# A change to a kernel

A Trainium2 kernel in Tile. Each change is traced through the code before it is run; then its result is given, and at the end why.

## The inputs

From the reference program:

~~~python
D_MODEL = 1024
BATCH = 1
SEQ = 512
DEPTH = 1
GRID_W = 64
CTX_LEN = 256
CTX_CHUNK = 64
N_MOD = 6
EPS = 1e-6
HG_HEADS = 8
HG_HEAD_K = 128
HG_HEAD_V = D_MODEL // HG_HEADS
HG_KEY = HG_HEADS * HG_HEAD_K
HG_VAL = HG_HEADS * HG_HEAD_V
GLA_HEADS = 4
GLA_KEY = D_MODEL // 2
GLA_VAL = D_MODEL
GLA_HEAD_K = GLA_KEY // GLA_HEADS
GLA_HEAD_V = GLA_VAL // GLA_HEADS
GLA_GATE_RANK = 16
GLA_GATE_NORMALIZER = 16.0
IN_SIZES = (HG_KEY, HG_KEY, HG_KEY, HG_VAL, HG_VAL,
            GLA_KEY, GLA_KEY, GLA_VAL, GLA_VAL, GLA_GATE_RANK, GLA_GATE_RANK,
            D_MODEL, D_MODEL)
D_IN = 3 * HG_KEY + 2 * HG_VAL + 2 * GLA_KEY + 2 * GLA_VAL + 2 * GLA_GATE_RANK + 2 * D_MODEL
PEER_HEADS = 8
PEER_N_KEYS = 128
PEER_EXPERTS = PEER_N_KEYS * PEER_N_KEYS
PEER_QUERY_DIM = 256
PEER_SUB_DIM = PEER_QUERY_DIM // 2
PEER_TOPK = 16
PEER_BLOCK = 128
DEPTH_2 = 2
HA = 4
DA = 64
HB = 8
NOPE_B = 64
ROPE_B = 32
V_B = 64
Q_RANK = 256
KV_RANK = 128
HC = 8
KVC = 2
G_C = HC // KVC
def setup_inputs(seed=0):
    out = dict(first_inputs(seed))
    for name, value in second_inputs(seed + 1).items():
        if name != "x":
            out[name + "_2"] = value
    return out
def setup_inputs(seed=0):
    import zlib
    import numpy as np
    out = dict(_drawn_inputs(seed))
    spreads = {}
    factors = {'ctx': 3.703,
     'c_ctx': 5.358,
     'ada_b': 3.591,
     'hgrn_norm_g': 4.377,
     'gla_gk_w': 3.103,
     'gla_gk_b': 8.0,
     'gla_norm_g': 5.253,
     'norm_ffn_g': 8.0,
     'peer_wq': 3.518,
     'peer_k1': 3.608,
     'peer_k2': 3.591,
     'peer_u': 3.932,
     'peer_v': 3.519,
     'g_norm1_2': 8.0,
     'g_diff_2': 8.0,
     'g_cq_2': 8.0,
     'g_ckv_2': 8.0,
     'sink_2': 8.0,
     'b_gate_2': 8.0,
     'g_norm2_2': 6.61,
     'conv_b_2': 7.085,
     'g_final_2': 2.835}
    for name, (base, spread) in spreads.items():
        noise = np.random.default_rng([zlib.crc32(name.encode()), seed]).standard_normal(out[name].shape)
        drawn = base * np.exp(spread * noise) if base else spread * noise
        out[name] = jnp.asarray(drawn.astype(out[name].dtype))
    for name, factor in factors.items():
        out[name] = (out[name] * factor).astype(out[name].dtype)
    return out
~~~

## The kernel

This version passes the check below. Parts that the changes do not touch are left out, as marked.

~~~python
import math
from contextlib import ExitStack
import numpy as np
import concourse.bass as bass
import concourse.tile as tile
from concourse import mybir
from concourse.bass import IndirectOffsetOnAxis
F32 = mybir.dt.float32
F16 = mybir.dt.float16
F32R = mybir.dt.float32r
I32 = mybir.dt.int32
U32 = mybir.dt.uint32
AF = mybir.ActivationFunctionType
OP = mybir.AluOpType
AX = mybir.AxisListType
PSUM = bass.MemoryType.PSUM
DRAM = bass.MemoryType.DRAM
P = 128
D = 1024
T = 512
C = 256
N2 = T + C
KT = D // P
# ... lines 24 to 26 left out
NCH = 8
# ... lines 28 to 33 left out
NS = 64
DT = T - NS
NSL = 64
# ... lines 37 to 47 left out
    at = 0
# ... lines 49 to 63 left out
def body(tc, I, O, dbg=None):
    nc = tc.nc
    V, S, TE, G, SP = nc.vector, nc.scalar, nc.tensor, nc.gpsimd, nc.sync
    es = ExitStack()
    def pool(name, bufs=1, space=None, side=None, ctx=es):
        kw = {}
        if space is not None:
            kw["space"] = space
        if side is not None:
            kw["side"] = side
        return ctx.enter_context(tc.tile_pool(name=name, bufs=bufs, reuse_waits="tile", **kw))
# ... lines 75 to 78 left out
    wts = pool("wts")
    sm = pool("sm")
# ... lines 81 to 87 left out
        at = VEC[name][0] + i
# ... lines 89 to 101 left out
    def getw(src, n=1024, F=1024):
        raw = wts.tile([P, 1024], F32, tag="wr", name="wr", bufs=NWR)
        SP.dma_start(raw[:, :F], src)
        hi = wts.tile([P, 1024], F32R, tag="wh", name="wh", bufs=3)
        lo = wts.tile([P, 1024], F32R, tag="wl", name="wl", bufs=3)
# ... lines 107 to 111 left out
    def mm3(ps, ah, al, bh, bl, start, stop):
        TE.matmul(ps, ah, bh, start=start, stop=False)
        TE.matmul(ps, ah, bl, start=False, stop=False)
        TE.matmul(ps, al, bh, start=False, stop=stop)
    def mm_tiles(tiles, uu):
        for k in range(KT):
            for ps, wh, wl in tiles:
                mm3(ps, wh[:, k], wl[:, k], uu[:, 0, k], uu[:, 1, k], k == 0, k == KT - 1)
    def newton(y, v, n):
        t = sm.tile([P, 24], F32, tag="rs_n", name="rs_n", bufs=3)[:, :n]
        V.tensor_tensor(t, y, y, op=OP.mult)
        V.scalar_tensor_tensor(t, t, -0.5, v, op0=OP.mult, op1=OP.mult)
        V.scalar_tensor_tensor(y, t, 1.5, y, op0=OP.add, op1=OP.mult)
    def rsqrt(dst, v, n):
        t = sm.tile([P, 24], F32, tag="rs_t", name="rs_t", bufs=2)[:, :n]
        V.tensor_scalar(t.bitcast(I32), v.bitcast(I32), 1, None, op0=OP.logical_shift_right)
        V.tensor_scalar(dst.bitcast(I32), t.bitcast(I32), -1.0, float(0x5F3759DF), op0=OP.mult, op1=OP.add)
# ... lines 129 to 131 left out
        return sm.tile([P, 16], F32, tag=tag, name=tag, bufs=4)[:, :n]
    def tables():
        return tc.keep_in_program_order(S.preload_act_table_set(LN_EXP)).ins
    def power(dst, src, scale=1.0, bias=None, after=None):
        with tc.issue_after(after) if after is not None else ExitStack():
            S.activation(dst, src, AF.Ln, scale=scale, bias=0.0 if bias is None else bias)
            return S.activation(dst, dst, AF.Exp, scale=-0.5).ins
    def sum_rows(sq, mm, tag):
        ps = mm.tile([P, 512], F32, tag=tag, name="rs_R")[:, :sq.shape[-1]]
        TE.matmul(ps, ones, sq, start=True, stop=True)
        return ps
    class Stat:
        def __init__(self, np_, tag, n):
            self.np, self.tag, self.n, self.acc = np_, tag, n, None
        def add(self, x, scale=1.0, pin=False):
            keep = tc.keep_in_program_order if pin else (lambda i: i)
# ... lines 148 to 153 left out
        def tile(self):
            return self.np.tile([P, self.n], F32, tag=self.tag + "q", name="rR", bufs=1)
        def sums(self, mm, tag):
            return sum_rows(self.acc, mm, tag)
        def rms(self, mm, tag):
            R = self.tile()
            t = tables()
            power(R, self.sums(mm, tag), 1.0 / D, eps, t)
            return R
    def norm_r(src, n_tok, mm, wk, tag="mm"):
# ... lines 164 to 166 left out
        return st.rms(mm, tag)
# ... lines 168 to 176 left out
        V.tensor_scalar(t, x, ZMIN, None, op0=OP.max)
# ... lines 178 to 188 left out
    mod1 = cst.tile([P, 6, 8, 2], F32, name="mod1")
    mod2 = [cst.tile([P, 6, 8, 2], F32, name=f"mod2_{l}") for l in range(2)]
    ada_todo = [(I["adaT"], ("ada_b", 0), mod1, i, 16, (0,)) for i in range(32)]
# ... lines 192 to 196 left out
    def ada_step(wk, rows, n=1):
        for _ in range(min(n, len(ada_todo))):
            src, bias, dst, i, i0, which = ada_todo.pop()
            raw = wts.tile([P, 1024], F32, tag="wr", name="wa", bufs=NWR)
            SP.dma_start(raw, src[i])
            j, k = (i + i0) // 8, (i + i0) % 8
            for w in which:
                if k == 0:
                    ada_cols[w] = sm.tile([P, 8], F32, tag=f"ac{w}", name="ac", bufs=2)
                junk = wk.tile([P, 1024], mybir.dt.bfloat16, tag="aj", name="aj", bufs=1)
                V.scalar_tensor_tensor(junk, raw, 1.0, rows[w], op0=OP.mult, op1=OP.mult,
                                       accum_out=ada_cols[w][:, k:k + 1])
# ... lines 209 to 214 left out
        V.tensor_scalar(e, t, ZMIN, None, op0=OP.max)
# ... lines 216 to 218 left out
        V.tensor_tensor(t, t, e, op=OP.mult)
# ... lines 220 to 233 left out
    with ExitStack() as e1:
        er = ExitStack()
        mm = pool("mm1", 3, PSUM, ctx=e1)
        ops_ = pool("o1", 2, PSUM, ctx=er)
        gps = pool("g1", 3, PSUM, ctx=er)
        hp = pool("h1", ctx=e1)
        H = hp.tile([P, 2, KT, T], F32R, name="H")
        mz = pool("mz", ctx=e1)
        md = pool("md", 1, DRAM, ctx=e1).tile([16, P, T], F32, name="md")
        ew = ExitStack()
        hp = pool("h1b", ctx=ew)
        HC = hp.tile([P, 2, KT, C], F32R, name="HC")
        with ExitStack() as e2:
            xp = pool("xin", side="right", ctx=e2)
# ... lines 248 to 254 left out
            def put(j, k, src, w=slice(0, 2)):
# ... lines 256 to 258 left out
                else:
                    V.tensor_scalar(mod1[:, 0, k, w], src, cv("ada_b", k), None, op0=OP.add)
# ... lines 261 to 270 left out
            def ada_dve(raw, j, k, w):
                junk = wa0.tile([P, 1024], mybir.dt.bfloat16, tag="aj", name="aj", bufs=1)
                col = acol[w][:, j, k:k + 1]
                V.scalar_tensor_tensor(junk, raw, 1.0, rows1[w], op0=OP.mult, op1=OP.mult, accum_out=col)
                if w == 0:
                    put(j, k, col, slice(0, 1))
            def put_ctx():
                for j in range(2):
# ... lines 279 to 285 left out
                    else:
                        V.tensor_tensor(mod1[:, 0, sl, 1], col, b, op=OP.add)
            def apply(w, k, src, R, hh):
                t = xp.tile([P, 512], F32, tag="nt", name="nt", bufs=3)[:, :R.shape[-1]]
                V.scalar_tensor_tensor(t, src[:, k], A1[:, k, w:w + 1], R, op0=OP.mult, op1=OP.mult)
                B = mod1[:, 0, k, w:w + 1]
# ... lines 292 to 319 left out
            for k in range(KT):
                for m in range(4):
                    sl = slice(m * P, (m + 1) * P)
                    wh, wl = wv_[k // 4]
                    mm3(pv_[m // 2][:, m % 2 * 256:m % 2 * 256 + 256], H[:, 0, k, sl], H[:, 1, k, sl],
                        wh[:, k % 4], wl[:, k % 4], k == 0 and m % 2 == 0, k == KT - 1 and m % 2 == 1)
                for (wh, wl), ps in zip(wf_, pf_):
                    mm3(ps, wh[:, k], wl[:, k], H[:, 0, k], H[:, 1, k], k == 0, k == KT - 1)
# ... lines 328 to 338 left out
        wk = pool("wk1", ctx=er)
# ... lines 340 to 344 left out
        ps = gps.tile([P, 512], F32, tag="g", name="lps")[:, :4]
# ... lines 346 to 361 left out
        def proj(n_ctx=True, lat=True):
            done = first.pop(0) if first else None
            wh, wl = done[0] if done else getw1(P)
# ... lines 365 to 367 left out
            elif lat:
                ps = mm.tile([P, 512], F32, tag="mm", name="pj")
                mm_tiles([(ps, wh, wl)], H)
                out.append(ps)
            if n_ctx:
                pc = mm.tile([P, 512], F32, tag="mm", name="pjc")[:, :C]
                mm_tiles([(pc, wh, wl)], HC)
                out.append(pc)
            return out
        def proj_v():
# ... lines 378 to 381 left out
            for (hh, nt, dst) in ((H, 4, vl), (HC, 2, vc)):
                for m in range(0, nt, 2):
                    if done and hh is H:
                        ps = done[1][m // 2]
                    else:
                        ps = mm.tile([P, 512], F32, tag="mm", name="pv")
                        for r in range(2):
                            sl = slice((m + r) * P, (m + r + 1) * P)
                            for k in range(KT):
                                wh, wl = ws[k // 4]
                                mm3(ps[:, r * 256:r * 256 + 256], hh[:, 0, k, sl], hh[:, 1, k, sl],
                                    wh[:, k % 4], wl[:, k % 4], k == 0, k == KT - 1)
# ... lines 394 to 436 left out
        def gla_dir(d, lg, sc, kf, q, v, vc, v0, dv, o, first, last):
# ... lines 438 to 495 left out
            for i0 in range(0, NCH, 2):
                j = i0 // 2 % per
                if j == 0:
                    U = [gps.tile([P, 512], F32, tag="g", name="U") for _ in range(2)]
                us = [(i, order[i], U[i % 2][:, j * dv:(j + 1) * dv]) for i in (i0, i0 + 1) if i < NCH - 1]
                for i, c, u in us:
                    TE.matmul(u, kr[c % 2][:, c // 2], v[:, c // 2, v0:v0 + dv], start=True, stop=True)
                for i, c, u in us:
# ... lines 504 to 508 left out
        def head_out(o, gate, gcol, yh):
# ... lines 510 to 512 left out
            for m in range(4):
                junk = wk.tile([P, 256], mybir.dt.bfloat16, tag="hj", name="hj", bufs=1)[:, :dv]
                S.activation(junk, o[m // per][:, m % per * dv:(m % per + 1) * dv], AF.Square, accum_out=ss[:, m:m + 1])
# ... lines 516 to 554 left out
        er.close()
        er = ExitStack()
        ops_ = pool("o1g", 2, PSUM, ctx=er)
        gps = pool("g1g", 3, PSUM, ctx=er)
        wk = pool("wk1g", ctx=er)
# ... lines 560 to 566 left out
        for hh, at, n in ((H, 0, T), (HC, T, C)):
            ps = mm.tile([P, 512], F32, tag="mm", name="grp")[:32, :n]
            for k in range(KT):
                mm3(ps, gwh[:, 0, k], gwh[:, 1, k], hh[:, 0, k], hh[:, 1, k], k == 0, k == KT - 1)
            S.copy(gr[:, at:at + n], ps)
        for h in range(4):
# ... lines 573 to 576 left out
            for d in range(2):
                y_ = wk.tile([P, N2], F32, tag=KL[0], name="gz", bufs=KL[1])
                for at, n in ((0, T), (T, C)):
                    ps = mm.tile([P, 512], F32, tag="mm", name="gkp")[:, :n]
# ... lines 581 to 600 left out
        er.close()
        ew.close()
        mb = pool("mm1b", 5, PSUM, ctx=e1)
        Y = pool("Y1", ctx=e1).tile([P, 2, KT, T], F32R, name="Y")
        ey = ExitStack()
        wk = pool("wk1b", ctx=ey)
# ... lines 607 to 622 left out
        for n in range(KT):
            acc = []
            ada_step(wk, row1, 4)
            for br in range(2):
                wh, wl = getw1(P)
                s_ = wk.tile([P, T], F32, tag="mg", name="mg", bufs=4)
                SP.dma_start(s_, md[2 * n + br])
                ps = mb.tile([P, 512], F32, tag="mm", name="br")
                for k in range(KT):
                    mm3(ps, wh[:, k], wl[:, k], yh[:, 0, br * 8 + k], yh[:, 1, br * 8 + k], k == 0, k == KT - 1)
# ... lines 633 to 636 left out
        ey.close()
        ehx = ExitStack()
        X = pool("xp", side="right", ctx=ehx).tile([P, KT, T], F32, name="X")
        SP.dma_start(X, I["xT"])
        spp = pool("spp", side="right", ctx=ehx)
        en = ExitStack()
        nv = pool("nv1", side="right", ctx=en)
        st = Stat(nv, "x", T)
        for n in range(KT):
            wh, wl = getw1(P)
            ps = mb.tile([P, 512], F32, tag="mm", name="wo")
            for k in range(KT):
                mm3(ps, wh[:, k], wl[:, k], Y[:, 0, k], Y[:, 1, k], k == 0, k == KT - 1)
            V.scalar_tensor_tensor(X[:, n], ps, mod1[:, 2, n, 0:1], X[:, n], op0=OP.mult, op1=OP.add)
            st.add(X[:, n])
    dump("x1", X)
    if dbg and dbg.get("stop") == 1:
        en.close()
        ehx.close()
        es.close()
        return
    Gd = pool("gd", 1, DRAM).tile([DT // TB, P, P * TB], F32, name="Gd")
    geld = pool("geld", 1, DRAM).tile([16, P, 8, DT], F32, name="geld")
    sidx = spp.tile([P, NSL], I32, name="sidx")
    sgate = spp.tile([P, NSL], F32, name="sgate")
    sdot = spp.tile([P, NSL], F32, name="sdot")
# ... lines 663 to 665 left out
    def fetch(wk, table, n, bufs):
        t = wk.tile([P, 1024], F32, tag="ut", name="ut", bufs=bufs)
        G.indirect_dma_start(t, None, table, IndirectOffsetOnAxis(ap=sidx[:, n:n + 1], axis=0))
        return t
    NUT = 4
    with ExitStack() as e1:
        mm = pool("mm2", 5, PSUM, ctx=e1)
        gps = pool("g2", 3, PSUM, ctx=e1)
        wk = wk2 = pool("wk2", ctx=e1)
        hp = pool("h2", ctx=e1)
        gl = pool("gl2", ctx=e1)
        H = hp.tile([P, 2, KT, T], F32R, name="H2")
        preu = [getw(I["peer_u"][i], P) for i in range(NPRE)]
        A = modA(None, "norm_ffn_g", 0, mod1, 4, 0, "A2")
        norm_apply(X, st.rms(gps, "g"), A, mod1[:, 3, :, 0], H, nv)
        en.close()
        wk = wk2
        rp = pool("rp2", side="right", ctx=e1)
# ... lines 684 to 689 left out
        hb = wk.tile([P, 4, T], F16, name="hb")
        iob = wk.tile([P, P, 4], F16, name="iob")
        hrow = rp.tile([P, 1024], F32, name="hrow")
        V.tensor_copy(iob, iota[:, :, None].to_broadcast([P, P, 4]))
        rows = {}
        for (i, j) in RANKS:
            rows[i] = rows.get(i, 0) + 1
        def top16(v_, i_, src, n):
            s2 = wk.tile([P, P], F32, tag="s2", name="s2", bufs=2)[:, :n]
            V.max(v_[:, 0:8], src)
            V.max_index(i_[:, 0:8], v_[:, 0:8], src)
            V.match_replace(s2, v_[:, 0:8], src, -3.0e38)
            V.max(v_[:, 8:16], s2)
            V.max_index(i_[:, 8:16], v_[:, 8:16], s2)
        def router():
            for h in range(8):
                vs, xs = [], []
                for half in range(2):
                    wh, wl = getw(I["wq"][h * 2 + half], P)
                    ps = mm.tile([P, 512], F32, tag="mm", name="pq")
                    for k in range(KT):
                        mm3(ps, wh[:, k], wl[:, k], H[:, 0, k], H[:, 1, k], k == 0, k == KT - 1)
                    q = wk.tile([P, T], F32, tag="q", name="q", bufs=2)
                    S.copy(q, ps)
                    yield 1.2
                    ps = gps.tile([P, 512], F32, tag="g", name="ps")
                    for m in range(4):
                        TE.matmul(ps[:, m * P:(m + 1) * P], q[:, m * P:(m + 1) * P], kk[:, half], start=True, stop=True)
                    s_ = wk.tile([P, 4, P], F32, tag="s", name="s", bufs=2)
                    S.copy(s_.rearrange("p a b -> p (a b)"), ps)
                    v_ = wk.tile([P, 4, 16], F32, tag="v", name="v", bufs=4)
                    i_ = wk.tile([P, 4, 16], U32, tag="i", name="i", bufs=4)
                    for m in range(4):
                        top16(v_[:, m], i_[:, m], s_[:, m], P)
                        if m == 1:
                            yield 3.3
                    x_ = wk.tile([P, 4, 16], F32, tag="x", name="x", bufs=4)
                    if half == 0:
                        V.tensor_scalar(x_, i_, 128.0, None, op0=OP.mult)
                    else:
                        V.tensor_copy(x_, i_)
                    vs.append(v_)
                    xs.append(x_)
                    yield 3.5
                cand = wk.tile([P, 2, 4, NCAND], F32, tag="cand", name="cand", bufs=1)
                for w, src in enumerate((vs, xs)):
                    at = 0
                    for i in range(8):
                        n = rows[i]
                        V.tensor_tensor(cand[:, w, :, at:at + n], src[0][:, :, i:i + 1].to_broadcast([P, 4, n]),
                                        src[1][:, :, 0:n], op=OP.add)
                        at += n
                    V.tensor_tensor(cand[:, w, :, at:at + 8], src[0][:, :, 8:16],
                                    src[1][:, :, 0:1].to_broadcast([P, 4, 8]), op=OP.add)
                    yield 1.6
                tv = wk.tile([P, 4, 16], F32, tag="tv", name="tv", bufs=2)
                ti = wk.tile([P, 4, 16], U32, tag="ti", name="ti", bufs=2)
                for m in range(4):
                    top16(tv[:, m], ti[:, m], cand[:, 0, m], NCAND)
                    if m == 1:
                        yield 2.4
                V.tensor_tensor(gall[:, :, h], tv, tv[:, :, 0:1].to_broadcast([P, 4, 16]), op=OP.subtract)
                tf = wk.tile([P, 4, 16], F32, tag="tf", name="tf", bufs=2)
                V.tensor_copy(tf, ti)
                yield 2.8
                for hf in range(4):
                    eq = wk.tile([P, 16, NCAND], F32, tag="eq", name="eq", bufs=1)
                    V.tensor_tensor(eq, iota[:, None, :NCAND].to_broadcast([P, 16, NCAND]),
                                    tf[:, hf, :, None].to_broadcast([P, 16, NCAND]), op=OP.is_equal)
                    V.tensor_tensor(eq, eq, cand[:, 1, hf, None, :].to_broadcast([P, 16, NCAND]), op=OP.mult)
                    V.tensor_reduce(eall[:, hf, h * 16:(h + 1) * 16], eq, axis=AX.X, op=OP.add)
                    yield 3.0
                own(sidx[:, h * 8:h * 8 + 8], eall[:, 3, h * 16:h * 16 + 16].rearrange("p (s i) -> p s i", s=2))
                ready[0] += 8
            S.activation(gall, gall, AF.Exp)
            gs = wk.tile([P, 4, 8], F32, name="gs")
            V.tensor_reduce(gs, gall, axis=AX.X, op=OP.add)
            V.reciprocal(gs, gs)
            for m in range(4):
                V.tensor_tensor(gall[:, m], gall[:, m], gs[:, m, :, None].to_broadcast([P, 8, 16]), op=OP.mult)
            own(sgate.rearrange("p (h i) -> p h i", i=8), gall[:, 3].rearrange("p h (s i) -> p s h i", s=2))
            ei = wk.tile([P, 4, P], F32, tag="s", name="ei", bufs=2).bitcast(I32)
            V.tensor_copy(ei, eall)
            ab = wk.tile([P, 2, 4, P], I32, tag="ut", name="ab", bufs=NUT)
            V.tensor_scalar(ab[:, 0], ei, 7, None, op0=OP.logical_shift_right)
            V.tensor_scalar(ab[:, 1], ei, 127, None, op0=OP.bitwise_and)
            abf = wk.tile([P, 2, 4, P], F32, tag="ut", name="abf", bufs=NUT)
            V.tensor_copy(abf, ab)
            yield 4.0
            for w, src in enumerate((abf[:, 0], abf[:, 1], gall.rearrange("p m h i -> p m (h i)"))):
                tp = gps.tile([P, 512], F32, tag="g", name="tpg")
                for m in range(4):
                    TE.transpose(tp[:, m * P:(m + 1) * P], src[:, m], ident)
                S.activation(abg, tp, AF.Copy, scale=2.0 ** 15) if w == 2 else S.copy(hb[:, w], tp)
            S.copy(hb[:, 2], abg)
            V.tensor_tensor(hb[:, 3], abg, hb[:, 2], op=OP.subtract)
            yield 0.7
            for tb in range(DT // TB):
                stg = wk.tile([P, P, TB], F32, tag="stg", name="stg", bufs=2)
                for t4 in range(TB // 4):
                    t = tb * TB + t4 * 4
                    oh = wk.tile([P, 4, P, 4], F16, tag="oh", name="oh", bufs=2)
                    for i in (0, 2):
                        V.tensor_tensor(oh[:, i:i + 2], (oh[:, 0] if i else iob)[:, None].to_broadcast([P, 2, P, 4]),
                                        hb[:, i:i + 2, None, t:t + 4].to_broadcast([P, 2, P, 4]),
                                        op=OP.mult if i else OP.is_equal)
                    ps = gps.tile([P, 512], F32, tag="g", name="pg").rearrange("p (t a) -> p t a", t=4)
                    for j in range(4):
                        for i in range(2):
                            TE.matmul(ps[:, j], oh[:, 1, :, j], oh[:, 2 + i, :, j], start=i == 0, stop=i == 1)
                    S.activation(stg[:, :, t4 * 4:t4 * 4 + 4], ps.rearrange("p t a -> p a t"), AF.Copy, scale=2.0 ** -15)
                    yield 1.4
                SP.dma_start(Gd[tb], stg.rearrange("p a t -> p (a t)"))
        def own_dots():
            hf = wk.tile([P, KT, 2, NS], F32, tag="oh", name="hf", bufs=2)
            V.tensor_tensor(hf, r32(H[:, 0, :, None, DT:]).to_broadcast([P, KT, 2, NS]),
                            r32(H[:, 1, :, None, DT:]).to_broadcast([P, KT, 2, NS]), op=OP.add)
            for i in range(2):
                ps = gps.tile([P, 512], F32, tag="g", name="tph2")
                for k in range(4):
                    TE.transpose(ps[:, k * P:(k + 1) * P], hf[:, 4 * i + k].rearrange("p s t -> p (s t)"), ident)
                S.copy(hrow[:, i * 512:i * 512 + 512], ps)
            yield 1.2
            us, LAG = [], 3
            for n in range(NSL + LAG):
                if n < NSL:
# ... lines 816 to 823 stand in the diff
        lane, mine = router(), own_dots()
        WORK = 8 * 36.2 + 4.7 + 1.4 * DT / 4 + 1.3 * NSL
        spent = n_own = 0.0
        Hd = H[:, :, :, :DT]
        first = [(mm.tile([P, 512], F32, tag="mm", name="pu")[:, :DT], *w) for w in preu]
        mm_tiles(first, Hd)
        for a in range(P):
            if first:
                ps = first.pop(0)[0]
            else:
                wh, wl = getw(I["peer_u"][a], P)
                ps = mm.tile([P, 512], F32, tag="mm", name="pu")[:, :DT]
                mm_tiles([(ps, wh, wl)], Hd)
            t = gl.tile([P, DT], F32, tag="gel", name="gel", bufs=4)
            S.activation(t, ps, AF.Gelu)
            SP.dma_start(geld[a // GA, :, a % GA], t)
            if a % 8 in (1, 4, 6):
                ada_step(wk, rows2)
            while spent < WORK * min(1.0, (a + 1) / 122.0):
                c = next(lane, None)
                m = None
                if n_own == 0 or (n_own <= ready[0] and n_own < (NSL + 1) * (spent - 60.0) / (WORK - 90.0)):
                    m = next(mine, None)
                    n_own += 1
                if c is None and m is None:
                    m = next(mine, None)
                    n_own += 1
                    if m is None:
                        break
                spent += (c or 0.0) + (m or 0.0)
        for _ in lane:
            pass
        for _ in mine:
            pass
        S.activation(sdot, sdot, AF.Gelu)
        V.tensor_tensor(sgate, sgate, sdot, op=OP.mult)
    hd = pool("hd", 1, DRAM).tile([KT, P, T], F32, name="hd")
    hcd = pool("hcd", 1, DRAM).tile([KT, P, C], F32, name="hcd")
    gd2 = pool("gd2", 1, DRAM).tile([24, P, N2], F32, name="gd2")
    ehc = ExitStack()
    HC = pool("hcp", side="right", ctx=ehc).tile([P, KT, C], F32, name="HC")
# ... lines 865 to 871 stand in the diff
    maskr = cs2.tile([P, 3, P], F32R, name="maskr")
    S.copy(maskr[:, 0], ident)
    S.copy(maskr[:, 1], ca[:, CA["wprev"]:CA["wprev"] + 128])
    S.copy(maskr[:, 2], ca[:, CA["wnext"]:CA["wnext"] + 128])
    def mod_ctx(l, HC, RC, wk):
        eu = ExitStack()
        UC = pool(f"uc{l}", ctx=eu).tile([P, 2, KT, C], F32R, name=f"UC{l}")
        def fill():
            A = modA(None, "g_norm1", l * 8, mod2[l], 1, 1, f"An{l}1")
            norm_apply(HC, RC(), A, mod2[l][:, 0, :, 1], UC, wk)
# ... lines 882 to 888 stand in the diff
        LAG = 3
        vs, n_own = [], 0
        for g in range(NG):
            W = []
            GL = 4
            for a0 in range(0, GA, GL):
                gt = wk.tile([P, DT // TB, GL, TB], F32, tag="gt", name="gt", bufs=2)
                at = (g * GA + a0) * TB
                G.dma_start(gt.rearrange("p t a x -> p t (a x)"),
                             Gd[:, :, at:at + GL * TB].rearrange("t b x -> b t x"))
                ge = wk.tile([P, GL, DT], F32, tag="ge", name="ge", bufs=3)
                G.dma_start(ge, geld[g, :, a0:a0 + GL])
                for a in range(GL):
                    t3 = ge[:, a].rearrange("p (t x) -> p t x", x=TB)
                    V.tensor_tensor(t3, t3, gt[:, :, a], op=OP.mult)
# ... lines 904 to 924 stand in the diff
                        yps = mm.tile([P, 512], F32, tag="mm", name="yps")
                        for k in range(4):
                            TE.transpose(yps[:, k * P:(k + 1) * P], ys[:, (j + k) * P:(j + k + 1) * P], ident)
                    for i in range(2):
                        at = j % 4 * P + i * NS
                        V.scalar_tensor_tensor(X[:, j, DT:], yps[:, at:at + NS], mod1[:, 5, j, 0:1], X[:, j, DT:],
# ... lines 931 to 937 stand in the diff
                    st2.add(X[:, j], cv("final_g", j))
    assert len(ada_todo) == 48
    dump("x2", X)
    if dbg and dbg.get("stop") == 2:
        ehx.close()
        es.close()
        return
    pre2 = []
    def mod_lat(l, eu, HX, RX, GX, wk):
        pre2.extend(getw(I[f"w2_{l}"][i], P) for i in range(3))
        U = pool(f"u{l}", ctx=eu).tile([P, 2, KT, T], F32R, name=f"U{l}")
        A = modA(None, "g_norm1", l * 8, mod2[l], 1, 0, f"An{l}0")
        if GX is not None:
            V.tensor_tensor(A, A, GX, op=OP.mult)
        norm_apply(HX, RX(), A, mod2[l][:, 0, :, 0], U, wk)
        return U
    sums = []
    def r_first():
        sums.extend(st.sums(nps, "n") for st in (st1, st2))
        R = st2.tile()
        t = tables()
        V.tensor_scalar(R, sums[0], EPS / D, EPS * EPS, op0=OP.mult, op1=OP.add)
        V.scalar_tensor_tensor(R, sums[1], 1.0 / D, R, op0=OP.mult, op1=OP.add)
        power(R, R, after=t)
        return R
    U = mod_lat(0, eu, X, r_first, cv("final_g", 0, 8), nv)
    R = st1.tile()
    power(R, sums[0], 1.0 / D, eps)
    for k in range(KT):
        V.scalar_tensor_tensor(X[:, k], X[:, k], cv("final_g", k), R, op0=OP.mult, op1=OP.mult)
        SP.dma_start(hd[k], X[:, k])
        SP.dma_start(hcd[k], HC[:, k])
    dump("x3", X)
    en.close()
    HX = X
    for l in range(2):
        ctxq = l == 0
        NQ = N2 if ctxq else T
        QO = C if ctxq else 0
        wn = [0]
        w2 = I[f"w2_{l}"]
        def next2():
            wn[0] += 1
            return pre2.pop(0) if pre2 else w2[wn[0] - 1]
        M2 = mod2[l]
        ehc.close()
        ehx.close()
        yd = pool(f"yd{l}", 1, DRAM).tile([3, 4, P, NQ], F32, name=f"yd{l}")
        ea = ExitStack()
        tps = pool(f"tp5{l}", 1, PSUM, ctx=ea)
        ops_ = pool(f"op{l}", 1, PSUM, ctx=ea)
        mm = pool(f"mm5{l}", 2, PSUM, ctx=ea)
        sps = pool(f"sp{l}", 2, PSUM, ctx=ea)
        wk = pool(f"wk6{l}", side="right", ctx=ea)
        NP, NV = (9, 6) if ctxq else (11, 7)
        qnd = pool(f"qnd{l}", 1, DRAM, ctx=ea).tile([4, P, 2, NQ], F32R, name=f"qnd{l}")
        qrd = pool(f"qrd{l}", 1, DRAM, ctx=ea).tile([2, P, 2, NQ], F32R, name=f"qrd{l}")
        knd = pool(f"knd{l}", 1, DRAM, ctx=ea).tile([4, P, 2, N2], F32R, name=f"knd{l}")
        krd = pool(f"krd{l}", 1, DRAM, ctx=ea).tile([32, 2, N2], F32R, name=f"krd{l}")
        vbd = pool(f"vbd{l}", 1, DRAM, ctx=ea).tile([6, P, 512], F32, name=f"vbd{l}")
        kcd = pool(f"kcd{l}", 1, DRAM, ctx=ea).tile([P, 2, N2], F32R, name=f"kcd{l}")
        qcd = pool(f"qcd{l}", 1, DRAM, ctx=ea).tile([4, 2, P, NQ], F32R, name=f"qcd{l}")
        vcd = pool(f"vcd{l}", 1, DRAM, ctx=ea).tile([P, 6, P], F32, name=f"vcd{l}")
        def projT(src, lat=True, ctx=True, M=P, F=1024):
            wh, wl = src if isinstance(src, tuple) else getw(src, M, F)
            out = []
            for on, uu, n in ((lat, U, T), (ctx, UC, C)):
                if on:
                    ps = mm.tile([P, 512], F32, tag="mm", name="pj2")[:M, :n]
                    for k in range(KT):
                        mm3(ps, wh[:, k], wl[:, k], uu[:, 0, k], uu[:, 1, k], k == 0, k == KT - 1)
                    out.append(ps)
            return out
        def rope(dst, src, rows, n_tab):
            sh = wk.tile([P, T], F32, tag="rp", name="sh", bufs=1)[rows]
            V.stream_shuffle(sh, src, [i ^ 16 for i in range(32)])
            V.tensor_tensor(sh, sh, cb[rows, n_tab + 1], op=OP.mult)
            V.tensor_tensor(dst, src, cb[rows, n_tab], op=OP.mult)
            V.tensor_tensor(dst, dst, sh, op=OP.add)
        full = slice(0, P)
# ... lines 1018 to 1045 left out
        def softmax(sp, nk, sink=None):
            mn = small("mx")
            V.tensor_reduce(mn, sp[:, :nk], axis=AX.X, op=OP.min)
# ... lines 1049 to 1052 left out
            S.activation(pt[:, :nk], sp[:, :nk], AF.Exp, scale=-1.0, bias=mn, accum_out=z)
# ... lines 1054 to 1103 left out
        em = ExitStack()
        spans = ([(0, C)] if ctxq else []) + [(QO, T)]
        ckv = kslot("ckv")
        pps = [sps.tile([P, 1024], F32, tag="sp", name="pj2") for _ in range(2)] + [mm.tile([P, 512], F32, tag="mm", name="pj2")]
        ws = [next2() for _ in range(3)]
        cps = [pps[0][:, T:N2], pps[1][:, T:N2]]
        if ctxq:
            cps.append(mm.tile([P, 512], F32, tag="mm", name="pj2")[:, :C])
# ... lines 1112 to 1126 left out
        for hf in range(2):
            ws = [getw(next2(), 256) for _ in range(2)]
            for uu, nt, o0 in ((UC, 2, 0), (U, 4, 2)):
                for m in range(nt):
                    ps = mm.tile([P, 512], F32, tag="mm", name="pr2")[:, :256]
                    sl = slice(m * P, (m + 1) * P)
                    for k in range(KT):
                        wh, wl = ws[k // 4]
                        mm3(ps, uu[:, 0, k, sl], uu[:, 1, k, sl], wh[:, k % 4], wl[:, k % 4], k == 0, k == KT - 1)
                    S.copy(va[o0 + m][:, hf * 256:hf * 256 + 256], ps)
        wv = getw(I["ukv_v"][l], 512, 512)
        for m in range(6):
# ... lines 1139 to 1142 left out
            mm3(ps, ckv[:, 0, sl], ckv[:, 1, sl], wv[0], wv[1], True, True)
# ... lines 1144 to 1147 left out
        for t_ in range(4):
            st_ = [ptile("kb_s", F32R) for _ in range(2)]
            ps = sps.tile([P, 1024], F32, tag="sp", name="pkb")
            for a0, n in ((0, 512), (512, 256)):
                mm3(ps[:, a0:a0 + n], ukh[:, t_ * P:t_ * P + P], ukl[:, t_ * P:t_ * P + P], ckv[:, 0, a0:a0 + n],
# ... lines 1153 to 1156 left out
        for t_ in range(6):
# ... lines 1158 to 1160 left out
            for a0 in range(0, NQ, 512):
                a1 = min(NQ, a0 + 512)
                for k in range(2):
                    i = (t_ % 3) * 2 + k
                    mm3(ps[:, a0:a1], uqs[0][:, i], uqs[1][:, i], qn_[k][0][:, a0:a1], qn_[k][1][:, a0:a1], k == 0, k == 1)
# ... lines 1166 to 1222 left out
        def prep_c(i):
# ... lines 1224 to 1227 left out
            elif i == 5:
                vt = evac(projT(w2[20]), C, tag="th")
                st_ = wk.tile([P, N2], F32, tag="th", name="vc_s", bufs=TB2["th"])
                for c0, n in ((0, 512), (512, 256)):
                    tp = mm.tile([P, 512], F32, tag="mm", name="tpv")[:, :n]
# ... lines 1233 to 1256 left out
        def attn_b(h, Q, K):
            for q0, nq, nkt in groups:
                nk = nkt * P
                ws = []
                for m in range(nq):
                    sp = sps.tile([P, 1024], F32, tag="sp", name="spb")
                    for c0 in range(0, nk, 512):
                        c1 = min(nk, c0 + 512)
                        sl = slice(q0 + m * P, q0 + (m + 1) * P)
                        mm3(sp[:, c0:c1], Q[0:96, 0, sl], Q[0:96, 1, sl], K[0:96, 0, c0:c1], K[0:96, 1, c0:c1], True, True)
# ... lines 1267 to 1309 left out
        for bi, (q0, m) in enumerate(blocks):
# ... lines 1311 to 1314 left out
            for g in range(2):
                ws = []
                for r in range(4):
# ... lines 1318 to 1332 left out
                    i_ = g * 4 + r
                    p_, rz = softmax(sp, nk, (cv("sink", l * 8 + i_), nsink[:, i_:i_ + 1]))
# ... lines 1335 to 1345 left out
        eu.close()
        yp = pool(f"y{l}", ctx=em)
        acc = yp.tile([P, KT, NQ], F32, name=f"acc{l}")
        ea.close()
        if dbg and f"ya{l}" in dbg and f"yw{l}" in dbg:
            for i_, nm_ in enumerate(("ya", "yb", "yw")):
                for k in range(4):
                    SP.dma_start(dbg[f"{nm_}{l}"][:, k], yd[i_, k, :, QO:])
        Mh = pool(f"m{l}", ctx=em).tile([P, 2, KT, NQ], F32R, name=f"Mh{l}")
        with ExitStack() as e2:
            mm = pool(f"mm6{l}", 8, PSUM, ctx=e2)
            wk = pool(f"wk7{l}", side="right", ctx=e2)
            for n_ in range(3):
# ... lines 1359 to 1363 left out
                for jp in range(4):
                    wh, wl = getw(I[f"wb_{l}"][n_ * 4 + jp], P)
                    for jj in range(2):
# ... lines 1367 to 1369 left out
                        for a0, n in spans:
                            ps = mm.tile([P, 512], F32, tag="mm", name="pb")[:, :n]
                            for k in range(4):
                                mm3(ps, wh[:, jj * 4 + k], wl[:, jj * 4 + k], yh[:, 0, k, a0:a0 + n], yh[:, 1, k, a0:a0 + n],
# ... lines 1374 to 1381 left out
        ehx = ExitStack()
        HX = pool(f"hx{l}", side="right", ctx=ehx).tile([P, KT, T], F32, name=f"HX{l}")
        for k in range(KT):
            SP.dma_start(HX[:, k], hd[k])
        ehc = ExitStack()
        if ctxq:
            HC = pool(f"hc{l}", side="right", ctx=ehc).tile([P, KT, C], F32, name=f"HC{l}")
# ... lines 1389 to 1394 left out
        en = ExitStack()
        nv = pool(f"nv3{l}", side="right", ctx=en)
        nps = pool(f"nps3{l}", 2, PSUM, ctx=en)
        sts = {w: Stat(nv, f"t{w}", n) for _, _, n, w in toks}
        ef = ExitStack()
        us = {}
        if ctxq:
            us[1] = pool(f"fc{l}", side="right", ctx=ef).tile([P, 2, KT, C], F32R, name=f"U2{l}1")
        def ffn_in(w):
            A = modA(None, "g_norm2", l * 8, M2, 4, w, f"Af{l}{w}")
            norm_apply(HC if w else HX, sts[w].rms(nps, "n"), A, M2[:, 3, :, w], us[w], nv)
        with ExitStack() as e2:
            mm = pool(f"mm7{l}", 6, PSUM, ctx=e2)
            for j in range(KT):
                wh, wl = getw(I[f"wo_{l}"][j], P)
                for hh, a0, n, w in toks:
                    ps = mm.tile([P, 512], F32, tag="mm", name="pwo")[:, :n]
                    for k in range(KT):
                        mm3(ps, wh[:, k], wl[:, k], Mh[:, 0, k, a0:a0 + n], Mh[:, 1, k, a0:a0 + n], k == 0, k == KT - 1)
# ... lines 1414 to 1417 left out
        em.close()
        dump(f"hm{l}", HX)
        with ExitStack() as e2:
            pref = [getw(I[f"up_{l}"][i], P) for i in range(NPF[l])]
            us[0] = pool(f"f{l}", ctx=e2).tile([P, 2, KT, T], F32R, name=f"U2{l}0")
            ffn_in(0)
            sts = {w: Stat(nv, f"t{w}", n) for _, _, n, w in toks}
            mm = pool(f"mm8{l}", 6, PSUM, ctx=e2)
# ... lines 1426 to 1430 left out
            first = [[mm.tile([P, 512], F32, tag="mm", name="pup")[:, :n] for _, _, n, _ in toks] for _ in pref]
            for i, t_ in enumerate(toks):
                mm_tiles([(pp[i], *w) for pp, w in zip(first, pref)], us[t_[3]])
            def up_pair(f):
                ab = []
# ... lines 1436 to 1438 left out
                for half in range(2):
# ... lines 1440 to 1443 left out
                    pps.append([mm.tile([P, 512], F32, tag="mm", name="pup")[:, :n] for _, _, n, _ in toks])
                    for t_, ps in zip(toks, pps[half]):
                        mm_tiles([(ps, *w_)], us[t_[3]])
                for half in range(2):
# ... lines 1448 to 1456 left out
                    ab.append(t)
                S.activation(ab[0], ab[0], AF.Silu)
                V.tensor_tensor(ab[0], ab[0], ab[1], op=OP.mult)
                hd_ = wk.tile([P, 2, NQ], F32R, tag="hid", name="hid", bufs=GRP[0] + LEAD)
                split(hd_[:, 0], hd_[:, 1], ab[0])
                hid[f] = hd_
            def down(f0, n_, src):
                for j in range(KT):
                    wh, wl = getw(src[j], P, n_ * P)
                    for hh, a0, n, w in toks:
                        ps = mm.tile([P, 512], F32, tag="mm", name="pdn")[:, :n]
                        for k in range(n_):
                            h_ = hid[f0 + k]
                            mm3(ps, wh[:, k], wl[:, k], h_[:, 0, a0:a0 + n], h_[:, 1, a0:a0 + n], k == 0, k == n_ - 1)
# ... lines 1471 to 1481 left out
        ef.close()
        dump(f"h{l}", HX)
        if ctxq:
            dump("hc", HC)
            eu, UC, fill = mod_ctx(1, HC, lambda: sts[1].rms(nps, "n"), nv)
            fill()
            U = mod_lat(1, eu, HX, lambda: sts[0].rms(nps, "n"), None, nv)
            for k in range(KT):
                SP.dma_start(hd[k], HX[:, k])
        else:
            R = sts[0].rms(nps, "n")
# ... lines 1493 to 1495 left out
        en.close()
    ehc.close()
    ehx.close()
    es.close()
# ... lines 1500 to 1521 left out
        at, n = VEC[name]
# ... lines 1523 to 1604 left out
        at = np.cumsum([0, 512, 512, 512, 256, 128, 32, 512, 128, 128])
# ... lines 1606 to 1665 left out
~~~

## The check

Each version is built for the chip and then run in the instruction-level simulator with its race detector on. The run must end, and the outputs must be finite and agree with the reference within bounds. A version can fail by a data race, a semaphore race, a deadlock, NaN or inf, wrong values, a read of memory that it has not written, or a refusal by the build. The simulator fills memory that was never written with NaN and refuses most reads of bytes that still belong to an earlier tile. Tile gives a tile its slot at its first write; tiles of one tag take their slots in the order in which the code first writes them, while other ready work may be reordered; a deadlock over slots is found when the kernel is built. The race detector takes semaphore waits and drains, with what follows from them, as order. Queue order serves between TensorE's matmuls and transposes, except in the row-tile case below; on another engine it does not order a compute instruction's write after an earlier compute instruction's read, whatever the distance. It also counts as data races, when nothing orders them, two engines on one PSUM bank and 32-partition quadrant, reads included; two matmuls from different row tiles of one tiling mode into one bank and quadrant; and two Pool instructions in which different Q7 cores both read or both write the same 16 partitions, the cores being counted from each operand's start partition. A wait on an engine's compute instruction covers its earlier compute instructions. Most reads of SBUF or PSUM bytes last written under another tensor's name are refused, padding included.

## Change 1, to the kernel above

~~~diff
--- before.py
+++ after.py
@@ -816,8 +816,8 @@
                     us.append(fetch(wk, I["peer_ur"], n, NUT))
                 if n >= LAG:
                     junk = wk.tile([P, 1024], mybir.dt.bfloat16, tag="aj", name="aj", bufs=1)
-                    V.scalar_tensor_tensor(junk, us[n - LAG], 1.0, hrow, op0=OP.mult, op1=OP.mult,
-                                           accum_out=sdot[:, n - LAG:n - LAG + 1])
+                    tc.keep_in_program_order(V.scalar_tensor_tensor(
+                        junk, us[n - LAG], 1.0, hrow, op0=OP.mult, op1=OP.mult, accum_out=sdot[:, n - LAG:n - LAG + 1]))
                 yield 1.3 if n >= LAG else 0.0
         NG, GA = 16, 8
         ready = [0]
@@ -865,7 +865,6 @@
     SP.dma_start(HC, I["ctx2T"])
     en = ExitStack()
     nv = pool("nv2", side="right", ctx=en)
-    nps = pool("nps2", 2, PSUM, ctx=en)
     cs2 = pool("cs2")
     cb = cs2.tile([P, 4, T], F32, name="cb")
     SP.dma_start(cb, I["cb"])
@@ -882,7 +881,11 @@
         return eu, UC, fill
     eu, UC, fill = mod_ctx(0, HC, lambda: stc.rms(nps, "n"), nv)
     with ExitStack() as e1:
-        mm = pool("mm2b", 6, PSUM, ctx=e1)
+        NB = 6
+        accp = pool("acc2", 1, PSUM, ctx=e1)
+        accs = [accp.tile([P, 512], F32, name=f"acc2_{j}")[:, :DT] for j in range(NB)]
+        em = ExitStack()
+        mm = pool("mm2b", 2, PSUM, side="right", ctx=em)
         wk = pool("wk3", ctx=e1)
         stc, st1, st2 = Stat(nv, "c", C), Stat(nv, "x", T), Stat(nv, "y", T)
         ys = wk.tile([P, 1024], F32, name="ys")
@@ -904,21 +907,26 @@
                     w_ = wk.tile([P, 2, DT], F32R, tag="W", name="W", bufs=NW)
                     split(w_[:, 0], w_[:, 1], ge[:, a])
                     W.append(w_)
-            for j in range(KT):
+            for jn in range(KT):
+                j = (jn + NB) % KT if g == NG - 1 else jn
                 wh, wl = getw(I["peer_v"][g * KT + j], P)
-                ps = mm.tile([P, 512], F32, tag="mm", name="pvv")[:, :DT]
+                kept = j < NB
+                ps = accs[j] if kept else mm.tile([P, 512], F32, tag="mm", name="pvv")[:, :DT]
                 for a in range(GA):
-                    mm3(ps, wh[:, a], wl[:, a], W[a][:, 0], W[a][:, 1], a == 0, a == GA - 1)
-                V.scalar_tensor_tensor(X[:, j, :DT], ps, mod1[:, 5, j, 0:1], X[:, j, :DT], op0=OP.mult, op1=OP.add)
+                    mm3(ps, wh[:, a], wl[:, a], W[a][:, 0], W[a][:, 1], a == 0 and not (kept and g),
+                        a == GA - 1 and not (kept and g < NG - 1))
+                if not kept or g == NG - 1:
+                    V.scalar_tensor_tensor(X[:, j, :DT], ps, mod1[:, 5, j, 0:1], X[:, j, :DT], op0=OP.mult, op1=OP.add)
                 while n_own < NSL + LAG and n_own < (NSL + LAG) * (g * KT + j + 1) / ((NG - 2) * KT):
                     if n_own < NSL:
                         vs.append(fetch(wk, I["peer_vr"], n_own, LAG))
                     if n_own >= LAG:
                         n = n_own - LAG
                         if n == 0:
-                            V.tensor_scalar(ys, vs[n], sgate[:, n:n + 1], None, op0=OP.mult)
+                            i_ = V.tensor_scalar(ys, vs[n], sgate[:, n:n + 1], None, op0=OP.mult)
                         else:
-                            V.scalar_tensor_tensor(ys, vs[n], sgate[:, n:n + 1], ys, op0=OP.mult, op1=OP.add)
+                            i_ = V.scalar_tensor_tensor(ys, vs[n], sgate[:, n:n + 1], ys, op0=OP.mult, op1=OP.add)
+                        tc.keep_in_program_order(i_)
                     n_own += 1
                 if g == NG - 2:
                     if j % 4 == 0:
@@ -931,7 +939,9 @@
                                                op0=OP.mult, op1=OP.add)
                 if g == NG - 2:
                     stc.add(HC[:, j], pin=True)
-                if g == NG - 1 and j == 2:
+                if g == NG - 1 and jn == KT - NB:
+                    em.close()
+                    nps = pool("nps2", 2, PSUM, side="right", ctx=en)
                     fill()
                 if g == NG - 1:
                     st1.add(X[:, j])
~~~

### Trace

1. The hunks in order.
- Hunk 1: the `sdot` dot product in `own_dots` is wrapped in `tc.keep_in_program_order`; operands `junk`, `us[n - LAG]`, `hrow` and `sdot` are unchanged.
- Hunk 2: the PSUM pool `nps2` (2 bufs) is no longer opened before the peer_v phase.
- Hunk 3: `mm2b` goes from 6 bufs to 2, on the right side, under a new stack `em`; the new pool `acc2` holds six tiles `acc2_0..5` of `[P, 512]` fp32, cut to `[:, :DT]`.
- Hunk 4: the loop runs over `jn`, and `j` is rotated in the last group; columns `j < 6` accumulate in `accs[j]` over all 16 groups; `start`, `stop` and the update of `X[:, j, :DT]` become conditional; the `ys` updates are pinned.
- Hunk 5: in the last group `em` closes and `nps2` opens on the right side at `jn == KT - NB`, just before `fill()`.

2. PSUM banks. The Trainium skill, page "PSUM — Partial Sum Buffer", gives 8 banks of 2 KiB per partition. Each `acc2_j` is 512 × 4 = 2048 bytes, one bank, and each has its own name, so six tags take six banks. `mm2b` takes 2, for a total of 8. The pools `mm2` and `g2` ended with the earlier `e1` block. After `em.close()` the count is 6 + 2 for `nps2`, as `sum_rows` uses the one tag "n". Does the count ever reach 10? `em.close()` stands on the line before `nps = pool("nps2", ...)`, so 8 is the peak.

3. Loop indices, with KT = 8, NB = 6, NG = 16, GA = 8, DT = 448. For g = 0 to 14, `j = jn`. For g = 15, `j = (jn + 6) % 8` gives 6, 7, 0, 1, 2, 3, 4, 5. All eight columns appear once, and the weight index `g * KT + j` follows `j`, so the pairing of weights and columns holds.

4. Does any use of `mm` follow `em.close()`? The close fires at g = 15, `jn == 2`, where j = 0, at the end of that trip. The two unkept columns 6 and 7 ran at jn = 0 and 1, each read out by its `scalar_tensor_tensor`. Trips jn = 3 to 7 have j = 1 to 5, all kept, so `ps = accs[j]`. `yps = mm.tile(...)` sits under `if g == NG - 2:`, which is g = 14. The rotation puts the last `mm.tile` call at jn = 1.

5. Flags for a kept column. g = 0: `start` is `a == 0 and not (True and 0)`, true at a = 0; `stop` is false since 0 < 15. g = 7: both are false for every a. g = 15: `start` is false, and `stop` is true at a = 7. That is one group of 16 × 8 × 3 = 384 matmuls with one start. The same PSUM page states that a first matmul clears the written-bits over its whole bank, on the 32-partition quadrants it writes, and warns that a second group started there while the first is open would break the sum. Each `acc2_j` owns its bank, and `pvv` and `yps` live in `mm2b`, so no other start lands there. For j = 6 and 7 the flags reduce to `a == 0` and `a == GA - 1`.

6. Values. The old code added `ps_g * mod1[:, 5, j, 0:1]` to X sixteen times. The new code adds `(sum of ps_g) * mod1[...]` once at g = 15. The gate does not depend on g, so only fp32 rounding order differs. Does anything read `X[:, j, :DT]` before it is complete? At g = 14 the `yps` step touches only `X[:, j, DT:]`, columns 448 to 511. `st1.add(X[:, j])` and `st2.add` run at g = 15, after `if not kept or g == NG - 1:` has written that column in the same trip. The read covers columns 0 to 447, exactly those the matmuls wrote, with one PSUM input on VectorE, which is legal.

7. Slots of tag "mm" with 2 bufs at g = 14. j = 0: `yps` takes slot A and is read in trips 0 to 3 at `at` = 0 to 448. j = 4: the second `yps` takes slot B and is read up to j = 7. j = 6: `pvv` needs A, which frees after the j = 3 reads; those need only `ys`, the transposes and X. j = 7: `pvv` needs A again, which frees after the j = 6 update. In trip 7 VectorE updates X from `pvv`, then reads B for the last time. Is there a cycle? At most two tiles are live together, and each release depends on earlier lines only. At g = 15, jn = 0 and 1 take B and A in either order.

8. The `n_own` schedule with rotated `j`. The bound is 67 × (g·8 + j + 1) / 112. At g = 0, j = 0 it is 0.6, giving one step. At g = 13, j = 7 it is 67, so `n_own` reaches 67 and `ys` is complete before the transposes of g = 14. In g = 15 the first test `n_own < NSL + LAG` is false, and the rotation has no effect here.

9. The name `nps`. `mod_ctx(0, HC, lambda: stc.rms(nps, "n"), nv)` looks the name up only when `fill()` calls `RC()`. The assignment is in `body`, one line before `fill()`. `stc.add(HC[:, j], pin=True)` ends at g = 14, so `stc.acc` is whole. `fill()` fired at the third trip before and still does. `r_first` uses `nps` later, and `en.close()` follows it.

10. Pool order. In PSUM the right side holds `mm2b`, then `nps2` after it closes, while the left side holds `acc2` until `e1` ends. Each side opens and closes as a stack. The SBUF pool `wk3` opens after `mm2b` and outlives it, in another memory and on another side. The first write into the reused banks is `TE.matmul(ps, ones, sq, start=True, stop=True)`, which clears the bits and writes the 256 columns that `power` reads. It must follow the VectorE read of the last `pvv` tile in its own bank; that write-after-read is a Tile release wait under `reuse_waits="tile"`.

11. The pins. In phase three the VectorE program order holds the `t3` multiplies, the X updates and the `ys` updates. A pinned `ys` step n needs `vs[n]`, fetched into tag "ut" with 3 bufs. At `n_own` = 3, fetch 3 waits for slot 0, which the `ys` step n = 0 releases, and that step needs fetch 0, not fetch 3. The GpSimd queue also carries `gt` and `ge` loads, which wait on multiplies issued earlier in the code. In `own_dots`, 4 bufs serve a lag of 3; `ab` and `abf` share the tag, but are released by VectorE and TensorE work that does not need a later dot. The condition on the fetch, line 816, needs only `sidx`. The Trainium skill does not say how the pin is built; an edge along program order adds no backward wait in these sequences.

12. Weighing. Banks total 8 at every point, the flags form one clean group per bank, the slots at g = 14 fit in two, and the arithmetic is equivalent. The riskiest new access is the `nps2` matmul into banks just left by `mm2b`, closed by `j = (jn + NB) % KT if g == NG - 1 else jn` together with `em.close()`. A slot deadlock from the pins is the remaining, smaller risk. The version is expected to pass.

Verdict before the run: it passes the check (chance of passing: 80 in 100).

### Result

The version deadlocked.

~~~text
DeadlockException: Deadlock detected!
Tile hb_27432 (needed by I-27433, InstTensorScalarPtr from kernel.py::1093) is waiting for a slot of tag 'hb' (without tag= or offset=, a tile's tag is its name) of pool 'sm' (bufs=4); all of that tag's slots are held by hb_27184, hb_27246, hb_27308, hb_27370.
Tile abf_12955 (needed by I-12956, InstTensorCopy from kernel.py::777) is waiting for a slot of tag 'ut' of pool 'wk2' (bufs=4); all of that tag's slots are held by ab_12952, ut_12762, ut_12844, ut_12898.
Tile wr_13463 (needed by I-13464, InstDMACopy from kernel.py::104) is waiting for a slot of tag 'wr' (without tag= or offset=, a tile's tag is its name) of pool 'wts' (bufs=3); all of that tag's slots are held by wa_12997, wa_13197, wa_13423.
If the tiles on a line above must be live at the same time, raise bufs= for their tag or give some of them another tag.
  line 1671, in kernel: with tile.TileContext(nc) as tc:
~~~

## Trying a fix

In the message's second line `abf_12955` finds all 4 slots of "ut" held by `ab_12952` and three fetched tiles. `own_dots` fetches n, then reads n - 3, so three fetched rows await their dots at every pause. `router` then takes `ab` and `abf` without a yield: a fifth tile. The dot that would free a slot stands later in the code; hunk 1's pin holds it behind `V.tensor_copy(abf, ab)`, which needs that slot. Unpinned, it could run first. The `wr` and `hb` waits are likely consequences. With the pin kept, the repair must let `abf` start without a later dot. Tag "oh" has two slots of the same 4096 bytes, free of `hf` by then; raising `NUT` would cost space. The pinned `ys` step also follows the fetch needing its slot, so those swap.

~~~diff
--- before.py
+++ after.py
@@ -771,8 +771,8 @@
             ei = wk.tile([P, 4, P], F32, tag="s", name="ei", bufs=2).bitcast(I32)
             V.tensor_copy(ei, eall)
-            ab = wk.tile([P, 2, 4, P], I32, tag="ut", name="ab", bufs=NUT)
+            ab = wk.tile([P, 2, 4, P], I32, tag="oh", name="ab", bufs=2)
             V.tensor_scalar(ab[:, 0], ei, 7, None, op0=OP.logical_shift_right)
             V.tensor_scalar(ab[:, 1], ei, 127, None, op0=OP.bitwise_and)
-            abf = wk.tile([P, 2, 4, P], F32, tag="ut", name="abf", bufs=NUT)
+            abf = wk.tile([P, 2, 4, P], F32, tag="oh", name="abf", bufs=2)
             V.tensor_copy(abf, ab)
             yield 4.0
@@ -919,6 +919,4 @@
                     V.scalar_tensor_tensor(X[:, j, :DT], ps, mod1[:, 5, j, 0:1], X[:, j, :DT], op0=OP.mult, op1=OP.add)
                 while n_own < NSL + LAG and n_own < (NSL + LAG) * (g * KT + j + 1) / ((NG - 2) * KT):
-                    if n_own < NSL:
-                        vs.append(fetch(wk, I["peer_vr"], n_own, LAG))
                     if n_own >= LAG:
                         n = n_own - LAG
@@ -928,4 +926,6 @@
                             i_ = V.scalar_tensor_tensor(ys, vs[n], sgate[:, n:n + 1], ys, op0=OP.mult, op1=OP.add)
                         tc.keep_in_program_order(i_)
+                    if n_own < NSL:
+                        vs.append(fetch(wk, I["peer_vr"], n_own, LAG))
                     n_own += 1
                 if g == NG - 2:
~~~

With `ab` and `abf` gone from "ut", fetch n needs only the slot of n - 4, whose dot is already in the code. In "oh", the copy frees `ab` and the transposes free `abf`, both before the first `oh` tiles are written. No tile grows, so the space total stays. The swapped fetch follows the step that frees its slot. What remains is a later fault, hidden so far, in the PSUM hand-over or in left-out lines; passing is likelier than not. Chance of passing: 77 in 100.

The patched version passed the check.

The run confirms that the patch, which moves `ab` and `abf`, ends the deadlock, and that the `wr` and `hb` waits, marked as likely consequences, went with it. The patched version was not run on a chip. The patch cures the fault and keeps every pin; `ab` can stand beside `hf` in the two slots of "oh", and `abf` now needs the slot that `hf` held. "at every pause" is too wide: the first and last pauses hold fewer fetched rows.

## Why change 1 failed

Tiles of one tag that must be live together cannot exceed `bufs`, unless a release that stands later in the code may run earlier. The rule comes from the code and the deadlock message. The same allocations stood in the version before the change: the dot was unpinned ready work there, and the scheduler could run it ahead of the copy.

On a chip. The build stops while the instructions are being ordered, so no program exists and nothing reaches a chip.

On a chip. The build stops while the instructions are being ordered, so no program exists and nothing reaches a chip.

The trace in hindsight. Step 11 went wrong: "`ab` and `abf` share the tag, but are released by VectorE and TensorE work that does not need a later dot." It checked how the two tiles are released and assumed that both could be allocated, without counting the tiles live at that point. The step's close, "an edge along program order adds no backward wait", missed that the slot wait is the backward edge, and that the pin removes the reordering that satisfied it. Step 12 ranked this risk second without that count. Step 6's "once at g = 15" holds for the kept columns only: columns 6 and 7 are still updated in each of the sixteen groups.

The counts of steps 2, 5 and 8 hold on recount (8 banks, 384 matmuls, bound 67 at g = 13). Step 11's remark that the condition on the fetch at line 816 "needs only `sidx`" is also off: line 816, printed in the diff, is the fetch itself under `if n < NSL:`, and besides `sidx` it needs a free slot of tag "ut".

To carry over. When a change pins an instruction that releases a tile slot in program order, count every tile of that tag live at each allocation issued before it, lagged fetches and other users of the tag included. If the count exceeds `bufs` and the pin holds the release behind an instruction that waits for the slot, the earlier version depended on reordering that the pin removes. A release that can still run before the waiting instruction, as one on another engine may, is no such case.
